# A change to a kernel

A Trainium2 kernel in raw Bass. Each change is traced through the code before it is run; then its result is given, and at the end why.

## The inputs

From the reference program:

~~~python
D_MODEL = 1024
BATCH = 1
SEQ = 256
DEPTH = 2
N_MIXERS = 2
D_FF = 2816
NORM_EPS = 1e-6
N_NORMS = 6
MACARON_WEIGHT = 0.5
GLA_HEADS = 4
GLA_DK = D_MODEL // 2
GLA_DV = D_MODEL
GLA_HK = GLA_DK // GLA_HEADS
GLA_HV = GLA_DV // GLA_HEADS
GLA_RANK = 16
GLA_GATE_NORMALIZER = 16.0
GLA_CHUNK = 64
GLA_IN = 2 * GLA_DK + 2 * GLA_DV + GLA_RANK
SSD_EXPAND = 2
SSD_DI = SSD_EXPAND * D_MODEL
SSD_HEADDIM = 64
SSD_HEADS = SSD_DI // SSD_HEADDIM
SSD_STATE = 128
SSD_GROUPS = 8
SSD_HPG = SSD_HEADS // SSD_GROUPS
SSD_CONV = 4
SSD_CHUNK = 64
SSD_CONV_DIM = SSD_DI + 2 * SSD_GROUPS * SSD_STATE
SSD_IN = SSD_DI + SSD_CONV_DIM + SSD_HEADS
kernel_name = 'hybrid_gla_ssd_macaron_sandwich'
_drawn_inputs = setup_inputs
def setup_inputs(seed: int = 0) -> dict:
    key = jax.random.key(seed)
    ks = jax.random.split(key, 20)
    f32 = jnp.float32
    n_gla = (DEPTH + 1) // 2
    n_ssd = DEPTH // 2
    def nrm(k, shape, scale):
        return jax.random.normal(k, shape, f32) * scale
    x = nrm(ks[0], (BATCH, SEQ, D_MODEL), 1.0)
    ffn_w_gate = nrm(ks[1], (DEPTH, 2, D_MODEL, D_FF), D_MODEL ** -0.5)
    ffn_w_up = nrm(ks[2], (DEPTH, 2, D_MODEL, D_FF), D_MODEL ** -0.5)
    ffn_w_down = nrm(ks[3], (DEPTH, 2, D_FF, D_MODEL), D_FF ** -0.5)
    norm_gain = 1.0 + nrm(ks[4], (DEPTH, N_NORMS, D_MODEL), 0.05)
    gla_w_in = nrm(ks[5], (n_gla, D_MODEL, GLA_IN), D_MODEL ** -0.5)
    gla_w_gk2 = nrm(ks[6], (n_gla, GLA_RANK, GLA_DK), GLA_RANK ** -0.5)
    gla_b_gk = nrm(ks[7], (n_gla, GLA_DK), 0.1)
    gla_norm = 1.0 + nrm(ks[8], (n_gla, GLA_DV), 0.05)
    gla_w_out = nrm(ks[9], (n_gla, GLA_DV, D_MODEL), GLA_DV ** -0.5)
    ssd_w_in = nrm(ks[10], (n_ssd, D_MODEL, SSD_IN), D_MODEL ** -0.5)
    ssd_conv_w = nrm(ks[11], (n_ssd, SSD_CONV, SSD_CONV_DIM), SSD_CONV ** -0.5)
    ssd_conv_b = nrm(ks[12], (n_ssd, SSD_CONV_DIM), 0.05)
    dt0 = jnp.exp(jax.random.uniform(ks[13], (n_ssd, SSD_HEADS), f32, math.log(1e-3), math.log(0.1)))
    ssd_dt_bias = dt0 + jnp.log(-jnp.expm1(-dt0))
    ssd_A_log = jnp.log(jax.random.uniform(ks[14], (n_ssd, SSD_HEADS), f32, 1.0, 16.0))
    ssd_D = 1.0 + nrm(ks[15], (n_ssd, SSD_HEADS), 0.1)
    ssd_norm = 1.0 + nrm(ks[16], (n_ssd, SSD_DI), 0.05)
    ssd_w_out = nrm(ks[17], (n_ssd, SSD_DI, D_MODEL), SSD_DI ** -0.5)
    return {'x': x, 'ffn_w_gate': ffn_w_gate, 'ffn_w_up': ffn_w_up, 'ffn_w_down': ffn_w_down,
            'norm_gain': norm_gain, 'gla_w_in': gla_w_in, 'gla_w_gk2': gla_w_gk2, 'gla_b_gk': gla_b_gk,
            'gla_norm': gla_norm, 'gla_w_out': gla_w_out, 'ssd_w_in': ssd_w_in, 'ssd_conv_w': ssd_conv_w,
            'ssd_conv_b': ssd_conv_b, 'ssd_dt_bias': ssd_dt_bias, 'ssd_A_log': ssd_A_log, 'ssd_D': ssd_D,
            'ssd_norm': ssd_norm, 'ssd_w_out': ssd_w_out}
def setup_inputs(seed=0):
    import zlib
    import numpy as np
    out = dict(_drawn_inputs(seed))
    spreads = {}
    factors = {}
    for name, (base, spread) in spreads.items():
        noise = np.random.default_rng([zlib.crc32(name.encode()), seed]).standard_normal(out[name].shape)
        drawn = base * np.exp(spread * noise) if base else spread * noise
        out[name] = __import__('jax').numpy.asarray(drawn.astype(out[name].dtype))
    for name, factor in factors.items():
        out[name] = (out[name] * factor).astype(out[name].dtype)
    return out
~~~

## The kernel

This version passes the check below. Parts that the changes do not touch are left out, as marked.

~~~python
import itertools
from contextlib import ExitStack
import concourse.bass as bass
from concourse import mybir
ALU = mybir.AluOpType
ACT = mybir.ActivationFunctionType
F32 = mybir.dt.float32
F32R = mybir.dt.float32r
I32 = mybir.dt.int32
P = 128
T = 256
NT = T // P
# ... lines 13 to 16 left out
UNIT = KD * UW
# ... lines 18 to 32 left out
NQ = 4
QW = UNIT // NQ
# ... lines 35 to 39 left out
PHASES = [("ffn", 0, 0), ("gla", 0, 0), ("ffn", 0, 1), ("ffn", 1, 0), ("ssd", 0, 0), ("ffn", 1, 1)]
NPH = len(PHASES)
# ... lines 42 to 65 left out
def gate_units_before(phase):
    return hidden_before(phase) + sum(PHASES[q][0] in PAIRED for q in range(phase))
# ... lines 68 to 99 left out
        self.before = self.base + self.k
# ... lines 101 to 104 left out
def trunk(nc, x, ffn_w_gate, ffn_w_up, ffn_w_down, norm_gain, gla_w_in, gla_w_gk2, gla_b_gk,
          gla_norm, gla_w_out, ssd_w_in, ssd_conv_w, ssd_conv_b, ssd_dt_bias, ssd_A_log, ssd_D,
          ssd_norm, ssd_w_out, out):
    with ExitStack() as ctx:
# ... lines 109 to 112 left out
        raw = sb("raw", [P, 4, UNIT])
        ws = sb("ws", [P, 4, 2, UNIT], F32R)
# ... lines 115 to 163 left out
        SP, E0, ROOT, ROOTP, ME0, MH, RPOST, TMP, MHP, RPRE, TMPP = (
            [sm[:, o + t:o + t + 1] for t in range(NT)] for o in (4, 6, 10, 12, 32, 34, 36, 38, 40, 42, 44))
# ... lines 166 to 178 left out
        gu_hi, gu_lo, gu_read, gu_mm = sem("gu_hi"), sem("gu_lo"), sem("gu_read"), sem("gu_mm")
# ... lines 180 to 191 left out
        x_ready, r_done, xn_ready = sem("x_ready"), sem("r_done"), sem("xn_ready")
# ... lines 193 to 218 left out
        def _(sp):
# ... lines 220 to 223 left out
            def load_cols(slot, w, col, count):
                dst = raw[:, slot, :].rearrange("p (k n) -> p k n", k=KD)
# ... lines 226 to 228 left out
                for h in (1, 0):
                    ks = slice(h * KD // 2, (h + 1) * KD // 2)
                    sp.dma_start(dst[:, ks, :], src[:, ks, :]).then_inc(loaded[slot], 16)
            def load_two(slot, w, col0, col1, count):
                dst = raw[:, slot, :].rearrange("p (k c n) -> p k c n", k=KD, c=2)
# ... lines 234 to 238 left out
            def load_rows(slot, w, row, count):
                dst = raw[:, slot, :].rearrange("p (j n) -> p j n", j=2)
# ... lines 241 to 245 left out
            def quarter(w, slot, q):
                dst = raw[:, slot, :].rearrange("p (k n) -> p k n", k=KD)
                ks = slice(2 * q, 2 * q + 2)
                sp.dma_start(dst[:, ks, :], cols(w, 0)[:, ks, :]).then_inc(first_in[q], 16)
            def load_gate_up(wg, colg, wu, colu, unit, h):
                ks = slice(h * KD // 2, (h + 1) * KD // 2)
                sp.wait_ge(gu_lo, unit * 4 + (2 * h - 2))
                for slot, w, col in ((0, wg, at(colg)), (1, wu, at(colu))):
                    dst = raw[:, slot, :].rearrange("p (k n) -> p k n", k=KD)
                    sp.dma_start(dst[:, ks, :], cols(w, col)[:, ks, :]).then_inc(gu_loaded[h], 16)
            def load_first(ph, slot):
# ... lines 257 to 259 left out
                if kind == "ffn":
# ... lines 261 to 264 left out
                    load_gate_up(wg, 0, wu, 0, gate_units_before(ph), slot)
                    return
                w, col0, col1 = (gla_w_in[0], 2048, 1024) if kind == "gla" else (ssd_w_in[0], 0, UW)
                load_gate_up(w, col0, w, col1, gate_units_before(ph), slot)
# ... lines 269 to 274 left out
            for ph, (kind, layer, which) in enumerate(PHASES):
                n0 = first_use(ph)
                if kind == "ffn":
                    wg, wu, wd = (w[layer, which] for w in (ffn_w_gate, ffn_w_up, ffn_w_down))
                    units = gate_units_before(ph)
# ... lines 280 to 304 left out
                else:
# ... lines 306 to 329 left out
                    sp.wait_ge(gu_lo, NQ * gate_units_before(ph + 1))
# ... lines 331 to 340 left out
                        load_out(0)
                    with sp.Fori(2, n - 1) as g:
                        load_p3(g)
                        load_p12(g + 1)
                        load_out(g - 1)
                    load_p3(n - 1)
                    load_first(ph + 1, 0)
                    load_first(ph + 1, 1)
                    load_out(n - 2)
                    load_out(n - 1)
            for t in range(NT):
                for n in range(2):
                    cs = slice(n * 512, (n + 1) * 512)
                    sp.wait_ge(x_ready, 4 * (NPH - 1) + 2 * t + n + 1)
                    sp.dma_start(out[0, t * P:(t + 1) * P, cs], xres[:, t, cs]).then_inc(stored, 16)
            sp.wait_ge(stored, 16 * 2 * NT)
        @block.gpsimd
        def _(pool):
            step = Links(pool, consts)
            step(pool.memset(ident[:, :], 0.0))
            step(pool.affine_select(out=ident[:, :], in_=ident[:, :], compare_op=ALU.not_equal, fill=1.0, base=0,
                                    pattern=[[-1, P]], channel_multiplier=1))
            assert step.k == CONST_IDENT
            step(pool.memset(zr[:, :].bitcast(F32), 0.0))
            for weight, col in EPS_COL.items():
                step(pool.memset(col, EPS / weight ** 2))
            assert step.k == CONST_EPS
            step(pool.memset(prow[:, 1, :], 0.0))
            step(pool.memset(tri[:, :], 1.0))
            step(pool.affine_select(out=tri[:, :], in_=tri[:, :], compare_op=ALU.is_ge, fill=0.0, base=0,
                                    pattern=[[1, P]], channel_multiplier=-1))
            step(pool.memset(ones[:, :], 1.0))
            step(pool.memset(wm[CH:P, :, 0, 0:CH], 0.0))
            step(pool.memset(feat[:, :, 0:CONV - 1], 0.0))
            assert step.k == CONST_ALL
            rows = "(t c) -> t c"
            prow_first = prow[:, 0, :]
            for dst, src in (
                    (prow_first, ssd_conv_w[0].rearrange("k (t c) -> (k t) c", c=P)),
                    (prow[0:32, 1, :], ssd_conv_b[0].rearrange(rows, c=P)),
                    (prow[GG0:GG0 + 8, 1, :], gla_norm[0].rearrange(rows, c=P)),
                    (prow[GS0:GS0 + 16, 1, :], ssd_norm[0].rearrange(rows, c=P)),
                    (prow[GB0:GB0 + 4, 1, :], gla_b_gk[0].rearrange(rows, c=P)),
                    (hb[:, 0, :], ssd_A_log.broadcast_to([P, SSD_H])),
                    (hb[:, 1, :], ssd_D.broadcast_to([P, SSD_H])),
                    (hb[:, 2, :], ssd_dt_bias.broadcast_to([P, SSD_H])),
                    (wgk, gla_w_gk2[0]),
                    (lrw[:, :, :], gla_w_in[0].rearrange("(k p) n -> p k n", p=P)[:, :, 3072:3072 + GLA_RANK]),
                    (dtw[:, :, :], ssd_w_in[0].rearrange("(k p) n -> p k n", p=P)[:, :, 6144:6144 + SSD_H])):
                if dst is prow_first:
                    pool.wait_ge(first_in[NQ - 1], 32)
                pool.dma_start(dst, src).then_inc(params_in, 16)
            pool.wait_ge(gu_loaded[1], 64)
            pool.dma_start(gpost[:, :], gain_row(1)).then_inc(gpost_in, 16)
            def causal(g):
                cols = exps[:, g * GROUP_COLS:(g + 1) * GROUP_COLS].rearrange("p (h i) -> p h i", i=P)
                pool.affine_select(out=cols, in_=cols, compare_op=ALU.is_ge, fill=NEVER, base=0,
                                   pattern=[[0, HPG * NT], [1, P]], channel_multiplier=-1).then_inc(cs_causal, 1)
            def side_products(g):
                G = groups_before("ssd")
                hs = bass.ds((g - 1) * HPG, HPG)
                def heads(ap, n):
                    return ap.rearrange("p t (h o) -> p t h o", o=1).broadcast_to([P, n, HPG, HD])
                def by_head(buf):
                    return buf[:, :, :].rearrange("p t (h d) -> p t h d", h=HPG)
                pool.wait_ge(tok_out, g - 1 + G + 1)
                pool.tensor_tensor(out=by_head(xw)[:, 0], in0=by_head(xtok)[:, 0],
                                   in1=dtv[:, WST, 0, hs].rearrange("p (h o) -> p h o", o=1).broadcast_to([P, HPG, HD]),
                                   op=ALU.mult).then_inc(tok_mul, 1)
                pool.tensor_tensor(out=by_head(xdt), in0=by_head(xtok), in1=heads(dtv[:, DT, :, hs], NT),
                                   op=ALU.mult).then_inc(tok_mul, 1)
                if not (isinstance(g, int) and g == 1):
                    pool.wait_ge(y_out, 2 * (g - 1 + G))
                for t in range(NT):
                    pool.tensor_tensor(out=by_head(dx)[:, t], in0=by_head(xtok)[:, t],
                                       in1=hb[:, 1, hs].rearrange("p (h o) -> p h o", o=1).broadcast_to([P, HPG, HD]),
                                       op=ALU.mult).then_inc(tok_mul, 1)
            for b in range(NPH):
                if b > 0 and PHASES[b - 1][0] != "ffn":
                    unit = gate_units_before(b)
# ... lines 421 to 429 stand in the diff
                if PHASES[b][0] == "ssd":
                    pool.wait_ge(cs_stored, 16)
                    def spread(g):
                        rows = cs_rows[g * HPG:(g + 1) * HPG, :].rearrange("(o h) t -> o h t", o=1).broadcast_to([P, HPG, T])
                        cols = exps[:, g * GROUP_COLS:(g + 1) * GROUP_COLS].rearrange("p (h t) -> p h t", h=HPG)
                        pool.dma_start(cols, rows).then_inc(cs_loaded[g], 16)
                    for g in range(MASKED_FIRST):
                        spread(g)
                    for g in range(MASKED_FIRST):
                        pool.wait_ge(cs_loaded[g], 16)
                        causal(g)
                    for g in range(MASKED_FIRST, SPREAD_FIRST):
                        spread(g)
                    pool.wait_ge(ssd_dve, SSD_WEIGHTS)
                    for g in range(1, SSD_G + 1):
                        side_products(g)
                        if g + SPREAD_FIRST - 1 < SSD_G:
                            spread(g + SPREAD_FIRST - 1)
                        if g + MASKED_FIRST - 1 < SSD_G:
                            pool.wait_ge(cs_loaded[g + MASKED_FIRST - 1], 16)
                            causal(g + MASKED_FIRST - 1)
        @block.scalar
        def _(act):
            def hi(slot, count):
                act.wait_ge(loaded[slot], (count + 1) * 32)
                if not (isinstance(count, int) and count == 0):
                    act.wait_ge(tile_mm[slot], count * 2)
                act.activation(ws[:, slot, 0, :], raw[:, slot, :], ACT.Copy).then_inc(hi_done[slot], 1)
            def hi_last(n, n0):
                act.wait_ge(loaded[SLOT_P3], (n + n0[SLOT_P3]) * 32)
                act.wait_ge(tile_mm[SLOT_P1], (n + n0[SLOT_P1]) * 2)
                act.activation(ws[:, SLOT_P1, 0, :], raw[:, SLOT_P3, :], ACT.Copy).then_inc(hi_done[SLOT_P3], 1)
            def hi_out_last(n, n0):
                act.wait_ge(loaded[SLOT_P3], (n + 1 + n0[SLOT_P3]) * 32)
                act.wait_ge(tile_mm[SLOT_P3], (n - 1 + n0[SLOT_P3]) * 2)
                act.activation(ws[:, SLOT_P3, 0, :], raw[:, SLOT_P3, :], ACT.Copy).then_inc(hi_done[SLOT_P3], 1)
            def tiles_out(slot, count, banks, outs, done, scales=(1.0, 1.0)):
                for c in range(2):
                    act.wait_ge(tile_mm[slot], count * 2 + c + 1)
                    act.activation(outs[c], ps[:, banks + c, 0:T], ACT.Copy, scale=scales[c]).then_inc(done, 1)
            def post_square(b, t, n):
                if n == 0:
                    act.wait_ge(y_half, NT * (b - 1) + t + 1)
                else:
                    act.wait_ge(tile_mm[SLOT_P3], 2 * used_before(b, SLOT_P3) - 1 + t)
                act.activation(JUNK[:, n * 512:(n + 1) * 512], ps[:, 2 * t + n, :], ACT.Square,
                               accum_out=SS[t][n]).then_inc(sq_post, 1)
                if n == 0:
                    w = weight_of(b - 1)
                    act.wait_ge(sq_post, 4 * (b - 1) + 2 * t + 1)
                    act.activation(E0[t], SS[t][0], ACT.Identity, scale=1.0 / (D * w ** 2),
                                   bias=EPS_COL[w]).then_inc(sq_eps, 1)
            def post_root(b, t):
                w = weight_of(b - 1)
                act.wait_ge(sq_post, 4 * (b - 1) + 2 * t + 2)
                act.wait_ge(sq_eps, NT * (b - 1) + t + 1)
                act.activation(ROOT[t], SS[t][1], ACT.Sqrt, scale=1.0 / (D * w ** 2), bias=E0[t]).then_inc(root_post, 1)
            def pre_root(b, t):
                if b == 0:
                    act.wait_ge(x_in[t], 16)
                else:
                    act.wait_ge(x_ready, 4 * (b - 1) + 2 * t + 2)
                act.activation(JUNK, xres[:, t, :], ACT.Square, accum_out=SP[t]).then_inc(sq_pre, 1)
                act.wait_ge(sq_pre, NT * b + t + 1)
                act.activation(ROOTP[t], SP[t], ACT.Sqrt, scale=1.0 / D, bias=EPS_COL[1.0]).then_inc(root_pre, 1)
            def pre_root_by_half(b, t):
                half = slice(0, D // 2)
                act.wait_ge(x_ready, 4 * (b - 1) + 2 * t + 1)
                act.activation(JUNK[:, half], xres[:, t, half], ACT.Square, accum_out=SP_HALF).then_inc(sq_half, 1)
                act.wait_ge(sq_half, 1)
                act.activation(E0_HALF, SP_HALF, ACT.Identity, scale=1.0 / D, bias=EPS_COL[1.0]).then_inc(sq_half, 1)
                half = slice(D // 2, D)
                act.wait_ge(x_ready, 4 * (b - 1) + 2 * t + 2)
                act.activation(JUNK[:, half], xres[:, t, half], ACT.Square, accum_out=SP[t]).then_inc(sq_pre, 1)
                act.wait_ge(sq_pre, NT * b + t + 1)
                act.wait_ge(sq_half, 2)
                act.activation(ROOTP[t], SP[t], ACT.Sqrt, scale=1.0 / D, bias=E0_HALF).then_inc(root_pre, 1)
            def x_high(b, t, ks):
                for k in ks:
                    act.wait_ge(xnT, 8 * b + 4 * t + k // 2 + 1)
                    act.activation(xT[:, k, 0, t * P:(t + 1) * P], ps[:, A + k // 2, (k % 2) * P:(k % 2 + 1) * P],
                                   ACT.Copy, scale=gcol[:, 16 * b + k:16 * b + k + 1]).then_inc(xT_hi, 1)
            def gate_up_hi(unit, q, first=None):
# ... lines 513 to 524 left out
                c = slice(q * QW, (q + 1) * QW)
                act.activation(ws[:, 0:2, 0, c], raw[:, 0:2, c], ACT.Copy).then_inc(gu_hi, 1)
# ... lines 527 to 543 left out
            def boundary(b):
# ... lines 545 to 548 left out
                if b == 0:
# ... lines 550 to 558 left out
                    pre_root(0, 0)
                    pre_root(0, 1)
# ... lines 561 to 564 left out
                if mixed:
                    unit = gate_units_before(b)
                    gate_up_hi(unit, 0)
                    pre_root(b, 0)
# ... lines 569 to 585 left out
                after_mixer = b < NPH and PHASES[b - 1][0] != "ffn"
                if after_mixer:
# ... lines 588 to 590 left out
                if not after_mixer:
# ... lines 592 to 595 left out
                if after_mixer:
                    post_root(b, 1)
                if b < NPH:
                    pre_root(b, 0)
                    x_high(b, 1, range(KD))
                    pre_root(b, 1)
            def ffn(ph):
                units, hiddens, inner = gate_units_before(ph), hidden_before(ph), inner_before(ph)
# ... lines 604 to 661 left out
            def gla_start(ph, n0):
                unit = gate_units_before(ph)
# ... lines 664 to 702 left out
            def ssd_start(ph, n0):
                unit = gate_units_before(ph)
# ... lines 705 to 738 left out
            def mixer(ph, kind, n):
# ... lines 740 to 743 left out
                def body(g, proj, scan, outp):
# ... lines 745 to 846 left out
                    if tail:
# ... lines 848 to 854 left out
                        else:
                            gate_up_hi(gate_units_before(ph + 1), 0, ph + 1)
# ... lines 857 to 886 left out
                    if tail:
                        for q in range(0 if ssd else 1, 2):
                            gate_up_hi(gate_units_before(ph + 1), q, ph + 1)
                    if not scan:
                        for q in range(2, NQ):
                            gate_up_hi(gate_units_before(ph + 1), q, ph + 1)
# ... lines 893 to 915 left out
        def _(dve):
            step = Links(dve, dve_step)
            def lo(slot, count):
                dve.wait_ge(hi_done[slot], count + 1)
                low_part(slot, slice(0, UNIT)).then_inc(lo_done[slot], 1)
            def lo_last(count):
                dve.wait_ge(hi_done[SLOT_P3], count + 1)
                dve.tensor_tensor(ws[:, SLOT_P1, 1, :], raw[:, SLOT_P3, :], ws[:, SLOT_P1, 0, :].bitcast(F32),
                                  ALU.subtract).then_inc(lo_done[SLOT_P3], 1)
            def lo_half(slot, count, h):
                dve.wait_ge(hi_done[slot], count + 1)
                c = slice(h * D, (h + 1) * D)
# ... lines 928 to 930 left out
            def low_part(slot, cols):
                return dve.tensor_tensor(ws[:, slot, 1, cols], raw[:, slot, cols], ws[:, slot, 0, cols].bitcast(F32),
                                         ALU.subtract)
            def rsqrt2(ss, width):
# ... lines 935 to 939 left out
                for _ in range(3):
                    for o, wait in ((0, step.start), (1, step)):
                        c = slice(o, o + 1)
# ... lines 943 to 949 left out
            def gained(b, t, n):
# ... lines 951 to 954 left out
                c = slice(n * 512, (n + 1) * 512)
# ... lines 956 to 966 left out
            def x_update(b, t, n):
                c = slice(n * 512, (n + 1) * 512)
                dve.wait_ge(post_read, 4 * (b - 1) + 2 * t + n + 1)
                dve.scalar_tensor_tensor(out=xres[:, t, c], in0=GAINED[t][:, c], scalar=RPOST[t], in1=xres[:, t, c],
                                         op0=ALU.mult, op1=ALU.add).then_inc(x_ready, 1)
            def pre_root(b, t):
                dve.wait_ge(sq_pre, NT * b + t + 1)
                step.start(dve.tensor_scalar(MHP[t], SP[t], -0.5 / D, -0.5 * EPS, ALU.mult, ALU.add))
                dve.wait_ge(root_pre, NT * b + t + 1)
                step(dve.reciprocal(RPRE[t], ROOTP[t]))
                newton(RPRE[t], MHP[t], TMPP[t], lambda ins: ins.then_inc(r_done, 1))
# ... lines 978 to 986 left out
            def x_scaled(b, t):
                dve.wait_ge(r_done, NT * b + t + 1)
                for n in range(2):
                    c = slice(n * 512, (n + 1) * 512)
                    if b > 0:
                        dve.wait_ge(x_ready, 4 * (b - 1) + 2 * t + n + 1)
                    dve.tensor_scalar(NORMED[:, t, c], xres[:, t, c], RPRE[t], None, ALU.mult).then_inc(xn_ready, 1)
            def x_low(b, t, ks):
                for k in ks:
                    dve.wait_ge(xT_hi, 16 * b + 8 * t + 2 * (k // 2) + 2)
                    dve.scalar_tensor_tensor(out=xT[:, k, 1, t * P:(t + 1) * P],
# ... lines 998 to 1000 left out
                                             op1=ALU.subtract).then_inc(xT_lo, 1)
            def gate_up_lo(unit, q):
                dve.wait_ge(gu_hi, unit * 4 + (q + 1))
                c = slice(q * QW, (q + 1) * QW)
                dve.tensor_tensor(ws[:, 0:2, 1, c], raw[:, 0:2, c], ws[:, 0:2, 0, c].bitcast(F32),
                                  ALU.subtract).then_inc(gu_lo, 1)
# ... lines 1007 to 1010 left out
            def hT_low(unit, t, bank):
                dve.wait_ge(h_hi, unit * 2 + t + 1)
                cs = slice(t * P, (t + 1) * P)
                dve.tensor_tensor(hT[:, 0, :, 1, cs], ps[:, bank + t, 0:T].rearrange("p (j n) -> p j n", j=2),
                                  hT[:, 0, :, 0, cs].bitcast(F32), ALU.subtract).then_inc(hT_ready, 1)
            def hidden_wide(unit, n):
                r = r_wide.rearrange("p (o n) -> p o n", o=1).broadcast_to([P, 2, T])
                gate, up = sums[:, 0:2, :], sums[:, 2:4, :]
                dve.wait_ge(hT_ready, unit * 2)
                dve.wait_ge(low_copied, 2 * n + 1)
                dve.tensor_tensor(gate, ps[:, A:A + 2, 0:T], low_sums[:, 0:2, :], ALU.add).then_inc(h_done, 1)
                dve.wait_ge(h_done, unit * 2 + 1)
                dve.tensor_tensor(gate, gate, r, ALU.mult).then_inc(gate_scaled, 1)
                dve.wait_ge(low_copied, 2 * n + 2)
                dve.tensor_tensor(up, ps[:, A + 2:A + 4, 0:T], low_sums[:, 2:4, :], ALU.add).then_inc(h_done, 1)
                dve.wait_ge(h_done, unit * 2 + 2)
                dve.tensor_tensor(up, up, r, ALU.mult).then_inc(up_scaled, 1)
                dve.wait_ge(up_scaled, n + 1)
                dve.wait_ge(silu_g, unit * 2 + 2)
                dve.tensor_tensor(up, up, gate, ALU.mult).then_inc(h_full, 1)
            def hT_low_wide(unit, par):
                dve.wait_ge(h_hi, unit * 2 + 2)
                dve.tensor_tensor(hT[:, par, :, 1, :], sums[:, 2:4, :], hT[:, par, :, 0, :].bitcast(F32),
                                  ALU.subtract).then_inc(hT_ready, 2)
            def boundary(b):
                mixed = b < NPH and not unscaled(b)
                if b == 0:
                    dve.wait_ge(gains_done, 1)
                    x_low(0, 0, range(KD // 2))
                    gate_up_lo(0, 0)
                    x_low(0, 0, range(KD // 2, KD))
                    for q in range(1, NQ):
                        gate_up_lo(0, q)
                    x_low(0, 1, range(KD))
                    pre_root(0, 0)
                    pre_root(0, 1)
                    return
                after_mixer = b < NPH and PHASES[b - 1][0] != "ffn"
                gained(b, 0, 0)
                gained(b, 0, 1)
                post_root(b, 0)
                if PHASES[b - 1][0] == "ffn" and not mixed:
                    hT_low(hidden_before(b) - 1, 1, C)
                x_update(b, 0, 0)
                x_update(b, 0, 1)
                if mixed:
                    unit = gate_units_before(b)
                    gate_up_lo(unit, 0)
                    quarter = slice(QW, 2 * QW)
                    dve.wait_ge(gu_loaded[0], unit * 32)
                    dve.wait_ge(gu_read, unit * 3 - 1)
                    dve.wait_ge(gu_hi, unit * NQ + 1)
                    dve.tensor_copy(ws[:, 0:2, 0, quarter], raw[:, 0:2, quarter]).then_inc(gu_hi, 1)
                    pre_root(b, 0)
                    x_scaled(b, 0)
                    hidden(hidden_before(b) - 1, 1, A)
                    gate_up_lo(unit, 1)
                    hT_low(hidden_before(b) - 1, 1, C)
                    gate_up_lo(unit, 2)
                    x_low(b, 0, range(KD))
                gained(b, 1, 0)
                if mixed:
                    gained(b, 1, 1)
                    post_root(b, 1)
                    x_update(b, 1, 0)
                    x_update(b, 1, 1)
                    gate_up_lo(unit, 3)
                    pre_root_by_half(b, 1)
                    x_scaled(b, 1)
                    x_low(b, 1, range(KD))
                    lo(SLOT_P3, first_use(b)[SLOT_P3] + 1)
                    return
                if b < NPH:
                    x_low(b, 0, range(KD if after_mixer else KD // 2))
                gained(b, 1, 1)
                post_root(b, 1)
                if b < NPH and PHASES[b - 1][0] == "ffn":
                    x_low(b, 0, range(KD // 2, KD // 2 + 2))
                x_update(b, 1, 0)
                if b < NPH and not after_mixer:
# ... lines 1091 to 1101 stand in the diff
                n0 = first_use(ph)
                if ph + 1 < NPH and not unscaled(ph + 1):
                    dve.wait_ge(small_hi, 2)
                    dve.tensor_tensor(sw[:, :, 1, 0:SSD_H], dtw[:, :, :], sw[:, :, 0, 0:SSD_H].bitcast(F32),
                                      ALU.subtract).then_inc(small_lo, 1)
                for t in range(NT):
                    dve.wait_ge(r_done, NT * ph + t + 1)
                def body(u, down, par, early):
                    unit = u + units
                    opening = ph == 0 and not early
                    if not opening:
                        lo(*down)
                    for q in range(3 if early else 2):
                        gate_up_lo(unit + 1, q)
                    hidden_wide(u + hiddens, u + (inner - 1))
                    hT_low_wide(u + hiddens, par)
                    if opening:
                        lo(*down)
                    for q in range(3 if early else 2, NQ):
                        gate_up_lo(unit + 1, q)
                for q in range(3):
                    gate_up_lo(units + 1, q)
                for t in range(NT):
                    hidden(hiddens, t, 0)
                gate_up_lo(units + 1, 3)
                lo(SLOT_DOWN[0], n0[SLOT_DOWN[0]])
                for t in range(NT):
                    hT_low(hiddens, t, 0)
                dve.wait_ge(r_spread, ffns_before(ph) + 1)
                body(1, (SLOT_DOWN[1], n0[SLOT_DOWN[1]]), 1, False)
                if ph == 0:
                    dve.wait_ge(small_hi, 1)
                    dve.tensor_tensor(sw[:, :, 1, 0:GLA_RANK], lrw[:, :, :], sw[:, :, 0, 0:GLA_RANK].bitcast(F32),
                                      ALU.subtract).then_inc(small_lo, 1)
                with dve.Fori(1, NF // 2) as i:
                    for c in range(2):
                        body(i * 2 + c, (SLOT_DOWN[c], i + n0[SLOT_DOWN[c]]), c, True)
                last = units + NF - 1
                lo(SLOT_DOWN[0], NF // 2 + n0[SLOT_DOWN[0]])
                follows = ph + 1 < NPH
                if follows and not unscaled(ph + 1):
                    hidden(hiddens + NF - 1, 0, A)
                    hT_low(hiddens + NF - 1, 0, C)
                    return
                if follows:
                    for q in range(3):
                        gate_up_lo(last + 1, q)
                for t in range(NT):
                    hidden(hiddens + NF - 1, t, A)
                hT_low(hiddens + NF - 1, 0, C)
                if follows:
                    gate_up_lo(last + 1, 3)
            def gla_start(ph, n0):
                reset = scr[:, 1, 1024:2048]
                dve.wait_ge(r_done, NT * ph + 2)
                dve.tensor_tensor(R2, R, R, ALU.mult).then_inc(r_squared, 1)
                lo(SLOT_P3, n0[SLOT_P3])
                dve.wait_ge(small_out, 1)
                dve.wait_ge(r_row, 1)
                dve.tensor_tensor(lrT, lrT, ps[0:GLA_RANK, E, 0:T], ALU.mult).then_inc(lr_scaled, 1)
                dve.wait_ge(xT_lo, 32)
                step(dve.memset(reset, 1.0))
                dve.memset(reset.rearrange("p (n i) -> p n i", i=CH)[:, :, 0:1], 0.0)
                z, et, g16 = scr[:, 0, 0:1024], scr[:, 0, 1024:2048], scr[:, 1, 0:1024]
                dve.wait_ge(gla_mm, 1)
                dve.wait_ge(cols_done, 1)
                for h in range(GLA_H):
                    step.start(dve.tensor_scalar(z[:, h * T:(h + 1) * T], ps[:, C + h // 2, (h % 2) * T:(h % 2 + 1) * T],
                                                 pcol[:, 1, GB0 + h:GB0 + h + 1], None, ALU.add))
                step.wait()
                dve.scalar_tensor_tensor(out=et, in0=z, scalar=-1.0, in1=z, op0=ALU.mult, op1=ALU.max).then_inc(gla_dve, 1)
                lo(SLOT_P1, n0[SLOT_P1] + 1)
                lo(SLOT_P2, n0[SLOT_P2] + 1)
                dve.wait_ge(gla_act, 2)
                dve.scalar_tensor_tensor(out=g16, in0=z, scalar=0.0, in1=et, op0=ALU.min, op1=ALU.subtract).then_inc(gla_dve, 1)
                dve.wait_ge(gla_dve, 2)
                dve.tensor_tensor_scan(out=z, data0=reset, data1=g16, initial=0.0, op0=ALU.mult,
                                       op1=ALU.add).then_inc(gla_dve, 1)
                dve.wait_ge(gla_dve, 3)
                def chunks(ap):
                    return ap.rearrange("p (n i) -> p n i", i=CH)
                dve.tensor_tensor(chunks(et), chunks(z), chunks(z)[:, :, CH // 2:CH // 2 + 1].broadcast_to([P, 16, CH]),
                                  ALU.subtract).then_inc(gla_dve, 1)
                dve.tensor_tensor(chunks(g16), chunks(z)[:, :, CH - 1:CH].broadcast_to([P, 16, CH]), chunks(z),
                                  ALU.subtract).then_inc(gla_dve, 1)
# ... lines 1187 to 1219 left out
            def ssd_start(ph, n0):
# ... lines 1221 to 1245 left out
                dve.tensor_tensor(dtv[:, TA, 0, :], dtv[:, CSL, 0, :], dtv[:, CS, 0, :], ALU.subtract).then_inc(ssd_dve, 1)
# ... lines 1247 to 1258 left out
                dve.tensor_copy(ws[:, slot, 0, :], raw[:, slot, :]).then_inc(hi_done[slot], 1)
                lo(slot, count)
            def mixer(ph, kind, n):
# ... lines 1262 to 1298 left out
                def body(g, proj, scan, outp):
# ... lines 1300 to 1306 left out
                    def transposed(bank):
                        par = 0 if scan else 1
                        for j in range(2):
                            dve.wait_ge(yT_hi, 2 * (g - 2 + G) + (2 if scan else j + 1))
                            dve.scalar_tensor_tensor(out=hT[:, par, j, 1, :],
# ... lines 1312 to 1314 left out
                                                     op1=ALU.subtract).then_inc(yT_lo, 1)
                    if not scan and not ssd:
                        gate_up_lo(gate_units_before(ph + 1), 0)
# ... lines 1318 to 1442 left out
                    if not scan:
                        for q in range(0 if ssd else 1, NQ - 2):
                            gate_up_lo(gate_units_before(ph + 1), q)
# ... lines 1446 to 1474 left out
        def _(pe):
            def gate_up(k, t, bank, parts=((0, 0), (0, 1), (1, 0))):
                for a, b in parts:
                    mm = pe.matmul(ps[:, bank + t, :].rearrange("p (s n) -> p s n", s=2), xT[:, k, a, t * P:(t + 1) * P],
                                   ws[:, 0:2, b, k * UW:(k + 1) * UW], start=(k == 0 and a + b == 0),
# ... lines 1480 to 1486 left out
            def rows_half(slot, par, n, ready, last):
                steps = [(0, 0, 0), (0, 0, 1), (1, 0, 0), (1, 0, 1), (0, 1, 0), (1, 1, 0)]
                for j, a, b in steps:
# ... lines 1490 to 1492 left out
                    mm = pe.matmul(ps[:, n, :], hT[:, par, j, a, 0:P], ws[:, slot, b, off:off + 512], start=False,
# ... lines 1494 to 1496 left out
            def down_half(slot, par, t, n, first=False, last=False, second=None, middle=None,
                          js=(0, 1)):
                for j in js:
# ... lines 1500 to 1503 left out
                    for a, b in ((0, 0), (0, 1), (1, 0)):
                        off = j * D + n * 512
                        mm = pe.matmul(ps[:, 2 * t + n, :], hT[:, par, j, a, t * P:(t + 1) * P], ws[:, slot, b, off:off + 512],
# ... lines 1507 to 1513 left out
            def x_transposed(b, t):
# ... lines 1515 to 1520 left out
                for k in range(KD):
                    if b == 0:
                        pe.wait_ge(x_in[t], 16)
                    elif unscaled(b):
                        pe.wait_ge(x_ready, 4 * (b - 1) + 2 * t + k // 4 + 1)
# ... lines 1526 to 1546 left out
            def feature_tiles(slot, banks, columns=(0, 1), free=None, low=None):
                for c in columns:
                    if free is not None:
                        pe.wait_ge(free[0], free[1] + c + 1)
                    def tile(k, of_w, of_x, start, stop):
                        off = k * UW + c * P
                        return pe.matmul(ps[:, banks + c, 0:T], ws[:, slot, of_w, off:off + P], xT[:, k, of_x, :],
                                         start=start, stop=stop, skip_group_check=True)
                    parts_by_weight(low if c == columns[0] else None, tile).then_inc(tile_mm[slot], 1)
            def token_tiles(slot, banks, tiles=(0, 1), home=None, low=None):
                for t in tiles:
                    def tile(k, of_w, of_x, start, stop):
                        return pe.matmul(ps[:, banks + t, 0:UW], xT[:, k, of_x, t * P:(t + 1) * P],
                                         ws[:, slot if home is None else home, of_w, k * UW:(k + 1) * UW],
# ... lines 1561 to 1572 left out
            def first_pair(ph, between=None):
                units = gate_units_before(ph)
                def part(t, k, a, b, stop=False):
                    return pe.matmul(ps[:, t, :].rearrange("p (s n) -> p s n", s=2), xT[:, k, a, t * P:(t + 1) * P],
                                     ws[:, 0:2, b, k * UW:(k + 1) * UW], start=(k + a + b == 0), stop=stop,
# ... lines 1578 to 1586 left out
                def low_weights(t, q):
                    pe.wait_ge(gu_lo, units * NQ + q + 1)
# ... lines 1589 to 1592 left out
                def both_weights(t, q):
                    pe.wait_ge(gu_lo, units * NQ + q + 1)
# ... lines 1595 to 1632 left out
            def ffn(ph):
                units, hiddens, inner = gate_units_before(ph), hidden_before(ph), inner_before(ph)
                n0 = first_use(ph)
                def sweep(u):
                    unit = u + units
                    for q in range(NQ):
# ... lines 1639 to 1645 left out
                        pe.wait_ge(gu_lo, unit * NQ + (q + 1))
# ... lines 1647 to 1653 left out
                def inner_sweep(u):
                    unit = u + units
                    first = isinstance(u, int) and u == 1
                    def weights(s, j, k, b):
                        return ws[:, s, b, k * UW + j * P:k * UW + (j + 1) * P]
                    for q in range(NQ):
# ... lines 1660 to 1668 left out
                        pe.wait_ge(gu_lo, unit * NQ + (q + 1))
# ... lines 1670 to 1684 left out
                def tile_sweep(u, t):
                    unit = u + units
                    pe.wait_ge(h_done, u * 2 + (2 * hiddens + t - 1))
                    for k in range(KD):
                        if k % 2 == 0:
                            pe.wait_ge(gu_lo, unit * 4 + (k // 2 + 1))
# ... lines 1691 to 1781 left out
            def ssd_start(ph, n0):
                G = groups_before("ssd")
                units = gate_units_before(ph)
                def pair(t, ks):
                    for k in ks:
                        if t == 0 and k % 2 == 0:
                            pe.wait_ge(gu_lo, units * 4 + (k // 2 + 1))
# ... lines 1789 to 1811 left out
                pe.wait_ge(gu_lo, units * NQ + NQ)
# ... lines 1813 to 1837 left out
            def mixer(ph, kind, n):
# ... lines 1839 to 1841 left out
                def body(g, proj, scan, outp):
# ... lines 1843 to 1876 left out
                    def scores(o, bank):
                        pe.wait_ge(feat_done, 4 * (o + G) + 4)
                        if ssd:
                            pe.transpose(ps[:, bank, 0:P], fm[:, 2, 0:P], ident[:, :])
                            for t in range(NT):
                                i = slice(t * P, (t + 1) * P)
                                mm = pe.matmul(ps[:, bank, P + t * P:2 * P + t * P], fm[:, 2, i], fm[:, 3, i], start=True,
                                               stop=True, skip_group_check=True)
                        else:
                            for c in range(4):
                                i, r = slice(c * CH, (c + 1) * CH), slice((c % 2) * CH, (c % 2 + 1) * CH)
# ... lines 1888 to 2078 left out
~~~

## The check

Each version is built for the chip and then run in the instruction-level simulator with its race detector on. The run must end, and the outputs must be finite and agree with the reference within bounds. A version can fail by a data race, a semaphore race, a deadlock, NaN or inf, wrong values, a read of memory that it has not written, or a refusal by the build. The simulator fills memory that was never written with NaN and refuses most reads of bytes that still belong to an earlier tile.

## Change 1, to the kernel above

~~~diff
--- before.py
+++ after.py
@@ -421,9 +421,11 @@
                     pool.wait_ge(gu_hi, unit * NQ + NQ)
                     pool.wait_ge(x_ready, 4 * (b - 1) + 2)
                     pool.wait_ge(gu_lo, unit * NQ + NQ - 2)
-                    c = slice((NQ - 2) * QW, (NQ - 1) * QW)
-                    pool.tensor_tensor(ws[:, 0:2, 1, c], raw[:, 0:2, c], ws[:, 0:2, 0, c].bitcast(F32),
-                                       op=ALU.subtract).then_inc(gu_lo, 1)
+                    for c in (slice((NQ - 2) * QW, (NQ - 1) * QW), slice((NQ - 1) * QW, NQ * QW)):
+                        if c.stop == NQ * QW:
+                            pool.wait_ge(x_ready, 4 * b)
+                        pool.tensor_tensor(ws[:, 0:2, 1, c], raw[:, 0:2, c], ws[:, 0:2, 0, c].bitcast(F32),
+                                           op=ALU.subtract).then_inc(gu_lo, 1)
                 if b > 0:
                     pool.wait_ge(post_read, 4 * b)
                     pool.dma_start(gpost[:, :], gain_row(2 * b + 1)).then_inc(gpost_in, 16)
@@ -1091,11 +1093,11 @@
                     x_low(b, 0, range(KD // 2 + 2, KD))
                 x_update(b, 1, 1)
                 if b < NPH:
-                    pre_root(b, 0)
+                    if not after_mixer:
+                        pre_root(b, 0)
                     x_low(b, 1, range(KD))
                     if after_mixer:
-                        dve.wait_ge(gu_lo, gate_units_before(b) * NQ + NQ - 1)
-                        gate_up_lo(gate_units_before(b), NQ - 1)
+                        pre_root(b, 0)
                     pre_root(b, 1)
             def ffn(ph):
                 units, hiddens, inner = gate_units_before(ph), hidden_before(ph), inner_before(ph)
~~~

### Trace

1. Hunks in order.
 - Pool, boundary after a mixer: the single low-part subtract on quarter 2 (`c` = columns 1024..1535 if UNIT is 2048) becomes a loop over quarters 2 and 3. Quarter 3 is preceded by `pool.wait_ge(x_ready, 4 * b)`, and each subtract increments `gu_lo`. Buffers: `ws[:, 0:2, 1, c]` written, `raw[:, 0:2, c]` and `ws[:, 0:2, 0, c]` read.
 - DVE `boundary`: when `after_mixer`, `pre_root(b, 0)` moves behind `x_low(b, 1, range(KD))`. The DVE wait on `gu_lo` and `gate_up_lo(..., NQ - 1)` are removed. Columns MHP, RPRE and TMPP, and semaphores `r_done`, `dve_step`, `gu_lo` are involved.

2. Which boundaries change? The Pool condition is `b > 0 and PHASES[b - 1][0] != "ffn"`, and DVE's is `b < NPH and PHASES[b - 1][0] != "ffn"`. Both hold at b = 2 (after gla) and b = 5 (after ssd). NPH is 6, so the Pool loop reaches 5 and the two conditions agree. b = 1, 3, 4 and 6 are untouched.

3. Count of `gu_lo` for unit U = `gate_units_before(b)`. After gla, DVE does quarter 0 through `gate_up_lo(gate_units_before(ph + 1), 0)`, then `range(1, NQ - 2)` gives quarter 1. After ssd, `range(0, 2)` gives both. Pool adds quarters 2 and 3. The values are 4U+1, 4U+2 (DVE), 4U+3, 4U+4 (Pool). The total stays four, so no later wait is starved or advanced by a surplus.

4. Quarter 3's inputs on Pool. Is `ws` high quarter 3 written first? `pool.wait_ge(gu_hi, unit * NQ + NQ)` stands before both subtracts, and ACT's mixer tail issues `for q in range(2, NQ): gate_up_hi(...)`, so all four highs are complete. That wait is the same one `gate_up_lo(unit, 3)` made on DVE: `gu_hi >= unit*4 + 4`. Hence the ordering against the load of `raw` and against older PE reads of that quarter is inherited equally by Pool. ACT's own waits at lines 513 to 524 are left out.

5. Operand legality: all three operands are SBUF tensors, same shape and dtypes as the quarter 2 subtract, and the op is an ordinary elementwise one. Pool touches no PSUM here. The two subtracts use disjoint columns, so the caution that consecutive Pool instructions are no barrier between Q7 cores has no dependent pair to bite on. Each core takes its instructions in sequence and completion needs all eight, so the first increment precedes the second.

6. Can `pool.wait_ge(x_ready, 4 * b)` hang? At b = 2 it asks for 8. DVE's `x_update(b, t, n)` increments four times per boundary: 5, 6, 7, 8 at b = 2. The last is `x_update(b, 1, 1)`, issued before either `pre_root` or `x_low(b, 1)`. Its prerequisites are `post_read` and the statistics of tile 1 from ACT and PE. Does that chain need Pool's quarter 3? In the old code quarter 3 was issued on DVE after `x_update(b, 1, 1)`, so nothing before the update could depend on it. At b = 5 the value is 20, reached likewise. The wait closes.

7. Pool afterwards: `pool.wait_ge(post_read, 4 * b)` and the `gpost` DMA. `x_ready >= 4*b` follows work needing `post_read` 4*b anyway (`x_update` waits `4 * (b - 1) + 2 * t + n + 1`, which is 4b for the last). The gain load is delayed by the `x_ready` wait and one subtract, and its user is the next boundary.

8. The removed DVE wait on `gu_lo`. It ordered Pool's increment to 4U+3 ahead of DVE's to 4U+4. DVE no longer makes that increment, but it makes the next: in `ffn`, `gate_up_lo(units + 1, q)` for q = 0, 1, 2. Could that reach `gu_lo` before Pool's quarter 3, letting PE's wait for 4U+4 pass on the wrong increment? DVE first needs `gu_hi >= (U+1)*4 + 1`. ACT's quarter 0 of unit U+1 overwrites `ws[:, 0:2, 0, 0:QW]`, so it must follow PE's last read of quarter 0 of unit U. The printed analogue is `dve.wait_ge(gu_read, unit * 3 - 1)` for quarter 1.

9. When does PE release quarter 0? Both token tiles use it. `first_pair` has separate `low_weights(t, q)` and `both_weights(t, q)`, each opening with `pe.wait_ge(gu_lo, units * NQ + q + 1)`. If tile 0 runs through q = 3 before tile 1 reads quarter 0, the release follows `gu_lo >= 4U+4`, so Pool's increment precedes the chain PE, ACT, DVE. The names and the lateness of tile 1 (its transposes need `x_ready` 4(b-1)+3 and 4b) point that way. The loop at lines 1595 to 1632 is left out, so this order is not shown. No printed line shows the contrary.

10. The SP reload of half 1 of unit U+1 waits `gu_lo >= (U+1)*4 + (2*1 - 2)` = 4U+4, now Pool's second subtract, which is the last reader of `raw` quarter 3. Quarter 2's read precedes it on the same queue. Half 0 waits 4U+2, covering quarters 0 and 1, both read on DVE. The reload is guarded, subject to step 9's ordering.

11. Did PE use `gu_lo >= 4U+4` as a proxy for `x_low(b, 1)`? Formerly quarter 3 was issued after it. At b = 3 the preceding `ffn` does `gate_up_lo(last + 1, 3)` before the boundary even starts, and the same `first_pair` with `units` arithmetic serves an unscaled ffn. There `gu_lo` says nothing about `x_low`, so its low-x reads need their own `xT_lo` waits. The early increment removes no visible protection.

12. Moving `pre_root(b, 0)`. It waits `sq_pre >= NT*b + 1` and `root_pre >= NT*b + 1`. ACT issues `pre_root(b, 0)`, `x_high(b, 1, ...)`, `pre_root(b, 1)`. `x_low(b, 1)` needs ACT's `x_high(b, 1)`, which needs `xnT` from PE's transposes gated by `x_ready`, not `r_done`. ACT's `pre_root(b, 0)` needs only `x_ready`. So DVE can pass `x_low` before publishing `r_done`. A PE wait on `r_done` ahead of the tile 1 transposes would hang, but none is printed, and `x_transposed` for `unscaled(b)` shows a wait on `x_ready`.

13. Registers of the move: `pre_root` writes columns indexed by t, disjoint for 0 and 1; `x_low` uses no `step` link. `r_done` still rises to 2b+1 then 2b+2, and `ffn` waits both before `hidden`. ACT rewrites SP and ROOTP only for the next boundary. The link counter follows program order through one `step` object, so its values move consistently.

14. Weighing: counts, operands, input readiness and the new `x_ready` wait close on printed lines. The riskiest new access is Pool's quarter 3 subtract, covered by `pool.wait_ge(gu_hi, unit * NQ + NQ)`; the riskiest order is DVE's first increment for unit U+1 against Pool's last for U, closed only through PE's `gu_lo` wait and the left-out `first_pair` order. A semaphore race there is the residual risk; a pass is expected.

Verdict before the run: it passes the check (chance of passing: 79 in 100).

### Result

The version failed with a semaphore race.

~~~text
SemaphoreRace: DVE (I-3233) increments semaphore 123:gu_lo from 52 to 53 and is not ordered after SP (I-227)'s wait for it >= 52, which can be met by Pool (I-681) (incremented it to 52) and also by this update: on hardware the wait may pass after either.
~~~

## Trying a fix

Step 8 names this race: at b = 2, unit 12, Pool's quarter 3 makes 52, DVE's quarter 0 of unit 13 makes 53, and SP's half 1 reload waits for 52. Removing DVE's wait opened it. DVE must wait for Pool's 4U+4; the boundary's end covers b = 5 too.

~~~diff
--- before.py
+++ after.py
@@ -1100,4 +1100,6 @@
                         pre_root(b, 0)
                     pre_root(b, 1)
+                    if after_mixer:
+                        dve.wait_ge(gu_lo, gate_units_before(b) * NQ + NQ)
             def ffn(ph):
                 units, hiddens, inner = gate_units_before(ph), hidden_before(ph), inner_before(ph)
~~~

Every DVE increment for unit U+1 now follows the increments that a wait for 4U+4 counts, so it can no longer stand in for Pool's. Pool's quarter 3 needs `x_ready` 4b, published by DVE before the new wait, and high parts already due in the mixer, so no cycle is visible. No count changes. The remaining risk is a left-out PE or ACT wait that relied on DVE's former quarter 3 coming after `x_low(b, 1)`. Chance of passing: 85 in 100.

The patched version passed the check.

The run confirms that the added wait ends the reported race and shows no second fault; the patched version was not run on a chip. It cures the fault and keeps Pool's quarter 3 and the later `pre_root(b, 0)`. It gives up the overlap of Pool's quarter 3 with the opening of DVE's `ffn`; just before `gate_up_lo(units + 1, q)` there would also do. "Removing DVE's wait opened it" is incomplete: that wait asked only for 4U+3, and DVE's own removed increment made 4U+4. "Step 8 names this race" is too wide: step 8 names the two increments but only PE's wait, and SP's wait stands in step 10.

## Why change 1 failed

A later increment is safe for a counted wait when it is ordered after the wait, or after the increments which that wait counted. Either is enough. The message names the first as missing, and the race is reported only because the second is missing too. Before the change DVE made both increments, in order, on one engine.

The run took in the whole kernel, so no wait in it, left-out lines included, orders DVE's increment to 53 after Pool's to 52. If DVE increments first, SP's wait passes early and SP can reload `raw` quarter 3 while Pool reads it.

The trace in hindsight. Step 8 asked the right question, about the removed `gu_lo` wait, but aimed it at PE's wait. Step 9 then closed it on an order in `first_pair` that it admitted "is not shown", adding "No printed line shows the contrary". An absent contrary line orders nothing, and the report shows that the chain through PE and ACT does not place DVE's increment after Pool's. Step 10 computed SP's threshold correctly, 4U+4, yet called the reload "guarded, subject to step 9's ordering" without asking which engines could raise the count to that value. Step 14 kept the race as only a residual risk.

Printed code was enough to distrust the pass. SP's half 0 passes at 4U+2, so quarter 0 of the next unit can be loaded with SP's half-1 wait still open, and `gate_up_lo` itself waits only on `gu_hi`. The count in step 3 was right but says nothing about the order of DVE's next increment against Pool's. The patched version adds the missing order as a printed line.

To carry over. When the last increment of a shared semaphore's group moves to another engine, take each wait on that value, including the DMA queue's, and require a line that orders the next group's first increment after the moved one or after that wait. A correct total is not enough.
